# A change to a kernel

A Trainium2 kernel in Tile for eight cores. Each change is traced through the code before it is run; then its result is given, and at the end why.

## The inputs

From the reference program:

~~~python
D_MODEL = 2048
BATCH = 1
SEQ = 256
DEPTH = 1
MEM_LEN = 256
CONV_WIDTH = 1024
CONV_K = 31
SSM_WIDTH = 1024
SSM_GROUP = 16
SSM_GROUPS = SSM_WIDTH // SSM_GROUP
SSM_STATE = 64
XA_HEADS = 4
XA_HEAD_DIM = D_MODEL // XA_HEADS
D_FF = 5632
FFN_K = 3
EPS = 1e-6
DT_MIN = 1e-3
DT_MAX = 1e-1
IN_COLS = 2 * CONV_WIDTH + SSM_WIDTH + 2 * D_MODEL
kernel_name = "griffin_gated_conformer_s5_hybrid"
~~~

The reference program's inputs, by name, type and shape, before any split over the cores:

~~~text
x: bfloat16 [1, 256, 2048]
mem: bfloat16 [1, 256, 2048]
mix_norm_g: bfloat16 [1, 2048]
w_in: bfloat16 [1, 2048, 7168]
conv_dw_w: bfloat16 [1, 31, 1024]
conv_dw_b: bfloat16 [1, 1024]
conv_ln_g: bfloat16 [1, 1024]
conv_ln_b: bfloat16 [1, 1024]
conv_w_pw: bfloat16 [1, 1024, 2048]
ssm_a_re: bfloat16 [1, 64, 64]
ssm_a_im: bfloat16 [1, 64, 64]
ssm_log_dt: bfloat16 [1, 64]
ssm_b_re: bfloat16 [1, 64, 64, 16]
ssm_b_im: bfloat16 [1, 64, 64, 16]
ssm_c_re: bfloat16 [1, 64, 16, 64]
ssm_c_im: bfloat16 [1, 64, 16, 64]
ssm_d: bfloat16 [1, 1024]
ssm_w_glu: bfloat16 [1, 1024, 4096]
w_out: bfloat16 [1, 2048, 2048]
xa_norm_g: bfloat16 [1, 2048]
mem_norm_g: bfloat16 [1, 2048]
xa_w_q: bfloat16 [1, 2048, 2048]
xa_w_kv: bfloat16 [1, 2048, 4096]
xa_w_o: bfloat16 [1, 2048, 2048]
ffn_norm_g: bfloat16 [1, 2048]
ffn_w_up: bfloat16 [1, 2048, 11264]
ffn_dw_w: bfloat16 [1, 3, 11264]
ffn_w_down: bfloat16 [1, 5632, 2048]
final_norm_g: bfloat16 [2048]
~~~

## The kernel

This version passes the check below. Parts that the changes do not touch are left out, as marked.

~~~python
import math
from concourse import mybir
import concourse.bass as bass
from concourse.masks import make_identity
BF = mybir.dt.bfloat16
F = mybir.dt.float32
H = mybir.dt.float16
A = mybir.AluOpType
ACT = mybir.ActivationFunctionType
X = mybir.AxisListType.X
AX = ("core_a", "core_b", "hbm")
G = [list(range(8))]
EPS = 1e-6
MAGIC = 12582912.0
TWO_PI = 6.2831845
S5 = 86016
GW = 123648
HC = 135936
def input_shard_spec():
    return {
        "mem": (None, None, AX),
        "xa_norm_g": (None, AX),
# ... lines 23 to 42 left out
def kernel(tc, ins, outs):
    nc = tc.nc
    V, S, T, P, SY = nc.vector, nc.scalar, nc.tensor, nc.gpsimd, nc.sync
    sync_dep = mybir.DependencyInfo(mybir.DependencyClass.Sync, mybir.DependencyReason.DATA)
    pid = SY.partition_id()
# ... lines 48 to 53 left out
    ):
        def sb(shape, dt, name):
            return pool.tile(shape, dt, name=name)
        def ob(shape, dt, name, off):
            return ov.tile(shape, dt, name=name, offset=off)
        def bank(name, dt=F):
            n = 512 if dt == F else 1024
            return pp.tile([128, n], dt, name=name, tag="bank")
        chain = []
        def wload(out, in_, depth=2):
            d = SY.dma_start(out=out, in_=in_)
            if len(chain) >= depth:
                tc.add_manual_dep(d.ins, chain[-depth].ins.name, sync_dep, reason="pace weights")
            chain.append(d)
            return d
        def wloads(tile, src, parts=2):
            n = tile.shape[1] // parts
            for i in range(parts):
                wload(tile[:, i * n : (i + 1) * n], src[:, i * n : (i + 1) * n])
        def exchange(moves):
            with tc.collective(replica_groups=G, shared_outs=[m[0] for m in moves], sems=1) as cc:
                (r,) = cc.sems
                tot = 0
                for dst, src, kw in moves:
                    tot += cc.remote_dma_broadcast_einops(dst, src, remote_sem=r, **kw)
                cc.wait_inc(r, tot, acquire=[m[0] for m in moves])
# ... lines 80 to 88 left out
        onb = sb([128, 1], BF, "onb")
        V.memset(onb[:], 1.0)
        dmy = sb([128, 1], F, "dmy")
        SY.dma_start(out=xs[:, :, 0:512], in_=xv[:, :, 0:512])
        S.dma_start(out=vecg[:], in_=ins["mix_norm_g"][0].rearrange("(r c) -> r c", c=128))
        SY.dma_start(out=xs[:, :, 512:1024], in_=xv[:, :, 512:1024])
        S.activation(dmy[:], onb[:], ACT.Exp)
        S.dma_start(out=ldt[:], in_=ins["ssm_log_dt"][0].rearrange("(j g) -> j g", g=2))
        SY.dma_start(out=xs[:, :, 1024:1536], in_=xv[:, :, 1024:1536])
        S.dma_start(out=vecs[0:4, :], in_=ins["ssm_a_re"][0].rearrange("(j g) p -> j (g p)", g=2))
        SY.dma_start(out=xs[:, :, 1536:2048], in_=xv[:, :, 1536:2048])
        S.dma_start(out=vecs[4:8, :], in_=ins["ssm_a_im"][0].rearrange("(j g) p -> j (g p)", g=2))
        wv = ins["w_in"][0].rearrange("(k p) c -> p k c", p=128)
        win = ob([128, 16, 896], BF, "win", 0)
        w_ssm, w_ca, w_cb, w_ga, w_gb = (win[:, :, 0:128], win[:, :, 128:256], win[:, :, 256:384], win[:, :, 384:640], win[:, :, 640:896])
        wloads(w_ssm, wv[:, :, bass.ds(2048 + pid * 128, 128)])
        S.dma_start(out=vecs[8:39, :], in_=ins["conv_dw_w"][0])
        for i, nm in enumerate(("ssm_b_re", "ssm_b_im")):
            S.dma_start(out=Bn[:, i], in_=ins[nm][0].rearrange("(j g) p h -> (g p) j h", g=2))
        XAG, MEG, FFG, DWB, SSD, LNG, LNB = 0, 2, 4, 6, 7, 8, 9
        SY.dma_start(out=ms[:], in_=ins["mem"][0].rearrange("(a p) d -> p a d", p=128))
# ... lines 110 to 113 left out
        SY.dma_start(out=xo[:], in_=xv[:, :, bass.ds(pid * 256, 256)])
# ... lines 115 to 127 left out
        idf = sb([128, 128], F, "idf")
# ... lines 129 to 142 left out
        on8 = sb([8, 1], F, "on8")
# ... lines 144 to 153 left out
        idh = sb([128, 128], H, "idh")
# ... lines 155 to 157 left out
        with nc.allow_low_precision("0/1 mask"):
            V.tensor_reduce(mask8[:], idf[:].rearrange("p (g h) -> p g h", h=16), X, A.add)
            V.tensor_reduce(mg2[:], idf[:].rearrange("p (g h) -> p g h", h=64), X, A.add)
        def rsqrt_cols(dst, src, scale):
            V.tensor_scalar(dst, src, scale, EPS, A.mult, A.add)
            P.tensor_tensor(dst, dst, nhalf[0 : dst.shape[0], 0 : dst.shape[1]], A.pow)
        def bcast_cols(col, name, eng=None):
            ps = bank("bc_" + name)
            for a in range(2):
                T.matmul(ps[:, a * 128 : (a + 1) * 128], col[:, a : a + 1].to_broadcast([128, 128]), idf[:], start=True, stop=True)
            t = sb([128, 256], F, "rb_" + name)
            (S.copy if eng is None else eng.tensor_copy)(t[:], ps[:, 0:256])
            return t
        def rstd_bcast(es, name, eng=None):
            ps = bank("ps_" + name)
            for a in range(2):
                T.matmul(ps[:, a : a + 1], es[:, a * 128 : (a + 1) * 128], on8[:], start=True, stop=True)
            col = sb([128, 2], F, "col_" + name)
            rsqrt_cols(col[:], ps[:, 0:2], 1.0 / 2048)
            return bcast_cols(col, name, eng)
        def sumsq_row(sq, name):
            ps = bank("sq_" + name)
            for c in range(2):
                T.matmul(ps[0:1, 0:256], onb[:], sq[:, c, :], start=c == 0, stop=c == 1)
            st = sb([1, 256], F, "st_" + name)
            V.tensor_copy(st[:], ps[0:1, 0:256])
            return st
        def vec_T(src, n, name, copy=True):
            ps = bank("pv_" + name, BF)
            T.transpose(ps[:, 0:n], src[:, :], idb[0:n, 0:n])
            t = sb([128, n], F, "vT_" + name)
            if not copy:
                return t, ps
            V.tensor_copy(t[:], ps[:, 0:n])
            return t
        def proj(w, src, col, ps):
            for k in range(16):
                T.matmul(ps, w[:, k, col : col + 128], src[:, k // 2, k % 2, :], start=k == 0, stop=k == 15)
# ... lines 196 to 199 left out
        dt_, ar, u1, mg, phi, cs, sn, t1, t2, nr, ni, den, zr, zi, k1, fr, k2, t3, t4, mdt = (sc[:, i] for i in range(20))
        def x_chunk(q):
            ptx = bank(f"ptx{q}", BF)
            pv = ptx[:].rearrange("p (k t) -> p k t", k=4)
            for k in range(4):
                for a in range(2):
                    T.transpose(pv[:, k, a * 128 : (a + 1) * 128], xs[:, a, (q * 4 + k) * 128 : (q * 4 + k + 1) * 128], idb[:])
            for k in range(4):
                kc = q * 4 + k
                V.tensor_scalar(xall[:, kc // 2, kc % 2], pv[:, k], vG[:, kc : kc + 1], None, A.mult)
        def x_sq(q2):
            for a in range(2):
                jk = ob([128, 1024], BF, "jk", HC + a * 2048)
                S.activation(jk[:], xs[:, a, q2 * 1024 : (q2 + 1) * 1024], ACT.Square, accum_out=xsq[:, a * 2 + q2 : a * 2 + q2 + 1])
# ... lines 214 to 216 left out
        dgw = ob([128, 31, 128], BF, "dgw", S5 + 29696)
        def dgw_part(k0, k1_):
            P.tensor_tensor(dgw[:, k0:k1_], idb[:].unsqueeze(1).to_broadcast([128, k1_ - k0, 128]), dw2[:, k0:k1_].unsqueeze(2).to_broadcast([128, k1_ - k0, 128]), A.mult)
        def frac(out, u, tmp):
            V.tensor_scalar(tmp, u, MAGIC, MAGIC, A.add, A.subtract)
            V.tensor_tensor(out, u, tmp, A.subtract)
# ... lines 223 to 237 left out
        V.tensor_tensor(mdt, dt_, ar, A.mult)
        V.tensor_scalar(u1, u1, 1.0 / (2 * math.pi), None, A.mult)
        x_chunk(3)
        S.activation(mg, mdt, ACT.Exp)
        x_sq(1)
        frac(phi, u1, k1)
        V.tensor_scalar(t3, phi, 0.25, None, A.add)
        frac(fr, t3, k2)
        V.tensor_tensor(t1, ar, ar, A.mult)
        V.tensor_tensor(t2, ai, ai, A.mult)
        for i in range(2):
            for g in range(2):
                V.tensor_tensor(bd[:, i].rearrange("p (j x) -> p j x", x=160)[:, :, g * 16 : g * 16 + 16], Bn[:, i], mg2[:, g : g + 1].unsqueeze(2).to_broadcast([128, 4, 16]), A.mult)
        V.tensor_tensor(den, t1, t2, A.add)
        V.reciprocal(den, den)
        dgw_part(0, 8)
# ... lines 254 to 258 left out
        S.activation(sn, phi, ACT.Sin, scale=TWO_PI)
        S.activation(cs, fr, ACT.Sin, scale=TWO_PI)
        us = sb([128, 256], H, "us")
        pu = bank("pu")
        proj(w_ssm, xall, 0, pu[:, 0:256])
        ang = ob([128, 4, 256], F, "ang", S5 + 4096)
        kk = ob([128, 4, 256], F, "kk", S5 + 8192)
        tc_ = ob([128, 4, 256], BF, "tc_", S5)
        ts_ = ob([128, 4, 256], BF, "ts_", S5 + 2048)
        hs = ob([128, 4, 256], H, "hs", S5 + 12288 + 2560)
        def table(jp):
            js = slice(2 * jp, 2 * jp + 2)
            for j in (2 * jp, 2 * jp + 1):
                V.tensor_scalar(ang[:, j], tix[:], phi[:, j : j + 1], None, A.mult)
            V.tensor_scalar(kk[:, js], ang[:, js], MAGIC, MAGIC, A.add, A.subtract)
            V.tensor_tensor(kk[:, js], ang[:, js], kk[:, js], A.subtract)
            S.activation(hs[:, js], kk[:, js], ACT.Sin, scale=TWO_PI / 2)
            S.activation(hs[:, js], hs[:, js], ACT.Square, scale=math.sqrt(2.0))
            S.activation(ts_[:, js], kk[:, js], ACT.Sin, scale=TWO_PI)
        table(0)
        rx_ = bcast_cols(xcol, "x", V)
        pwb = bank("pwb", BF)
        for i in range(2):
            for j in range(4):
                T.transpose(pwb[:, (i * 4 + j) * 128 : (i * 4 + j + 1) * 128], bd[:, i, j * 128 : (j + 1) * 128], idb[:])
        WB = ob([128, 8, 128], BF, "WB", S5 + 24576)
        S.activation(WB[:].rearrange("p a b -> p (a b)"), pwb[:], ACT.Copy)
        V.tensor_tensor(us[:], pu[:, 0:256], rx_[:], A.mult)
        table(1)
        vP = vec_T(vecp, 10, "p")
        pt = bank("pt_m", BF)
        ptv = pt[:, 0:512].rearrange("p (c t) -> p c t", c=2)
        for c in range(2):
            for a in range(2):
                T.transpose(ptv[:, c, a * 128 : (a + 1) * 128], ms[:, a, c * 128 : (c + 1) * 128], idb[:])
        zin = ob([128, 2, 4, 256], BF, "zin", S5 + 8192)
        zz = ob([128, 2, 4, 256], BF, "zz", S5 + 12288)
        bu = ob([128, 2, 4, 256], BF, "bu", S5 + 4096)
        tm = ob([128, 4, 4, 256], BF, "tm", S5 + 16384)
        for jp in range(2):
            for i in range(2):
                pb = bank(f"pb{jp}{i}")
                for j in range(2):
                    T.matmul(pb[:, j * 256 : (j + 1) * 256], WB[:, i * 4 + jp * 2 + j, :], us[:], start=True, stop=True)
                S.activation(bu[:, i, 2 * jp : 2 * jp + 2].rearrange("p j t -> p (j t)"), pb[:], ACT.Copy)
        xg = sb([128, 2, 256], H, "xg_m")
        for c in range(2):
            V.tensor_scalar(xg[:, c], ptv[:, c], vP[:, MEG + c : MEG + c + 1], None, A.mult)
        sq = sb([128, 2, 256], BF, "sqt_m")
        S.activation(sq[:], ptv, ACT.Square)
        for jp in range(2):
            js = slice(2 * jp, 2 * jp + 2)
            V.tensor_scalar(tc_[:, js], hs[:, js], -1.0, 1.0, A.mult, A.add)
        dgd = sb([128, 128], BF, "dgd")
        def s5_in(jp):
            js = slice(2 * jp, 2 * jp + 2)
            V.tensor_tensor(tm[:, 0, js], bu[:, 0, js], tc_[:, js], A.mult)
            V.tensor_tensor(tm[:, 3, js], bu[:, 0, js], ts_[:, js], A.mult)
            V.tensor_tensor(tm[:, 1, js], bu[:, 1, js], ts_[:, js], A.mult)
            V.tensor_tensor(tm[:, 2, js], bu[:, 1, js], tc_[:, js], A.mult)
            V.tensor_tensor(zin[:, 0, js], tm[:, 0, js], tm[:, 1, js], A.add)
            V.tensor_tensor(zin[:, 1, js], tm[:, 2, js], tm[:, 3, js], A.subtract)
        def s5_scan(jp):
            for j in (2 * jp, 2 * jp + 1):
                for i in range(2):
                    V.tensor_tensor_scan(zz[:, i, j], mg[:, j : j + 1].to_broadcast([128, 256]), zin[:, i, j], 0.0, A.mult, A.add)
        def s5_out(jp):
            js = slice(2 * jp, 2 * jp + 2)
            V.tensor_tensor(tm[:, 0, js], zz[:, 0, js], tc_[:, js], A.mult)
            V.tensor_tensor(tm[:, 1, js], zz[:, 1, js], ts_[:, js], A.mult)
            V.tensor_tensor(tm[:, 2, js], zz[:, 0, js], ts_[:, js], A.mult)
            V.tensor_tensor(tm[:, 3, js], zz[:, 1, js], tc_[:, js], A.mult)
        s5_in(0)
        pcb = bank("pcb")
        proj(w_cb, xall, 0, pcb[:, 0:256])
        cb = sb([128, 256], F, "cb")
        V.tensor_tensor(cb[:], pcb[:, 0:256], rx_[:], A.mult)
        S.activation(cb[:], cb[:], ACT.Tanh, scale=0.5)
        psm = bank("sq_m")
        for c in range(2):
            T.matmul(psm[0:1, 0:256], onb[:], sq[:, c, :], start=c == 0, stop=c == 1)
        st = sb([1, 256], F, "st_m")
        S.activation(st[:], psm[0:1, 0:256], ACT.Copy)
        mall = ob([128, 8, 2, 256], H, "all_m", 77824)
        es_m = sb([8, 256], F, "es_m")
# ... lines 344 to 351 left out
        V.tensor_tensor(ca[:], pca[:, 0:256], rx_[:], A.mult)
        V.scalar_tensor_tensor(hp[:, 30:286], cb[:], 1.0, ca[:], A.add, A.mult)
        gt = sb([128, 2, 2, 256], F, "gt")
        def gate(i, w, c):
            pg = bank(f"pg{i}{c}")
            proj(w, xall, c * 128, pg[:, 0:256])
            V.tensor_tensor(gt[:, i, c], pg[:, 0:256], rx_[:], A.mult)
            S.activation(gt[:, i, c], gt[:, i, c], ACT.Tanh, scale=0.5)
        pwc = bank("pwc", BF)
        cdv = cd[:].rearrange("p i g s -> p i (g s)")
        for i in range(2):
            for j in range(4):
                T.transpose(pwc[:, (i * 4 + j) * 128 : (i * 4 + j + 1) * 128], cdv[:, i, j * 128 : (j + 1) * 128], idb[:])
        WCr = ob([128, 2, 4, 128], BF, "WCr", HC + 10240)
        S.activation(WCr[:].rearrange("p i j c -> p (i j c)"), pwc[:], ACT.Copy)
        P.tensor_tensor(ni, mg, sn, A.mult)
        P.tensor_tensor(nr, mg, cs, A.mult)
# ... lines 369 to 377 left out
        WC = ob([128, 12, 128], BF, "WC", S5 + 26624)
# ... lines 379 to 388 left out
        P.tensor_tensor(wct[:, 1], WCr[:, 1], zrb, A.mult)
        P.tensor_tensor(WC[:, 4:8], wct[:, 0], wct[:, 1], A.add)
        V.tensor_scalar(dgd[:], idb[:], vP[:, SSD : SSD + 1], None, A.mult)
        s5_out(0)
        gate(0, w_ga, 0)
        pcv = bank("pcv")
        for k in range(31):
            T.matmul(pcv[:, 0:256], dgw[:, k], hp[:, k : k + 256], start=k == 0, stop=k == 30)
        s5_in(1)
        s5_scan(1)
        gate(0, w_ga, 1)
        hc = sb([128, 256], H, "hc")
        V.tensor_scalar(hc[:], pcv[:, 0:256], vP[:, DWB : DWB + 1], None, A.add)
        hsq = sb([128, 256], BF, "hsq")
        S.activation(hsq[:], hc[:], ACT.Square)
        phs = bank("phs")
        T.matmul(phs[0:1, 0:256], onh[:], hc[:], start=True, stop=True)
        T.matmul(phs[0:1, 256:512], onb[:], hsq[:], start=True, stop=True)
        hst = sb([1, 512], F, "hst")
        S.activation(hst[:], phs[0:1, :], ACT.Copy)
        hes = sb([8, 512], F, "hes")
        exchange([(hes[:], hst[:], dict(repeat="R p f -> S (R p) f"))])
        V.tensor_tensor(tm[:, 0, 2:4], zz[:, 0, 2:4], tc_[:, 2:4], A.mult)
        V.tensor_tensor(tm[:, 1, 2:4], zz[:, 1, 2:4], ts_[:, 2:4], A.mult)
        V.tensor_tensor(tm[:, 2, 2:4], zz[:, 0, 2:4], ts_[:, 2:4], A.mult)
        V.tensor_tensor(tm[:, 3, 2:4], zz[:, 1, 2:4], tc_[:, 2:4], A.mult)
        py = bank("py")
        T.matmul(py[:, 0:256], dgd[:], us[:], start=True, stop=False)
        for j in range(4):
            for q, w in enumerate((0, 8, 4, 4)):
                T.matmul(py[:, 0:256], WC[:, w + j, :], tm[:, q, j], start=False, stop=(j == 3 and q == 3))
        y = sb([128, 256], H, "y")
        S.activation(y[:], py[:, 0:256], ACT.Gelu_apprx_tanh)
        S.activation(dmy[:], onb[:], ACT.Silu)
        yall = ob([128, 8, 256], H, "yall", HC + 4096)
        exchange([(yall[:], y[:], dict(repeat="R p f -> S p R f"))])
        rm_ = rstd_bcast(es_m, "m", V)
        gate(1, w_gb, 0)
        d3 = sb([3, 11, 128], BF, "d3")
        d3f = d3[:].rearrange("k t c -> k (t c)")
        for src, dst, n in ((0, 0, 704), (5632 + 640, 704, 64), (5632, 768, 640)):
            SY.dma_start(out=d3f[:, dst : dst + n], in_=ins["ffn_dw_w"][0, :, bass.ds(src + pid * 704, n)])
        gq = sb([4, 512], BF, "gq")
        SY.dma_start(out=gq[:], in_=ins["final_norm_g"].rearrange("(q f) -> q f", q=4))
        wout = ob([128, 16, 256], BF, "wout", S5)
        wloads(wout, ins["w_out"][0].rearrange("(k p) c -> p k c", p=128))
        wloads(wkv[:, :, 256:512], kvv[:, :, bass.ds(2048 + pid * 256, 256)])
        wo = ob([128, 16, 256], BF, "wo", S5 + 8192)
        wloads(wo, ins["xa_w_o"][0].rearrange("(k p) c -> p k c", p=128))
        kvT = sb([128, 2, 2, 256], H, "kvT")
        KA = ob([128, 8, 2, 256], H, "KA", 45056)
        VA = ob([128, 8, 2, 256], H, "VA", 45056 + 8192)
        def kv_proj(i, c):
            pk = bank(f"pk{i}{c}")
            proj(wkv, mall, i * 256 + c * 128, pk[:, 0:256])
            V.tensor_tensor(kvT[:, i, c], pk[:, 0:256], rm_[:], A.mult)
        kvT = sb([128, 2, 2, 256], H, "kvT")
        KA = ob([128, 8, 2, 256], H, "KA", 45056)
        VA = ob([128, 8, 2, 256], H, "VA", 45056 + 8192)
        def kv_proj(i, c):
            pk = bank(f"pk{i}{c}")
            proj(wkv, mall, i * 256 + c * 128, pk[:, 0:256])
            V.tensor_tensor(kvT[:, i, c], pk[:, 0:256], rm_[:], A.mult)
        phc = bank("phc")
        for a in range(4):
            T.matmul(phc[:, a : a + 1], hes[:, a * 128 : (a + 1) * 128], on8k[:], start=True, stop=True)
        lc = sb([128, 8], F, "lc")
        S.activation(lc[:, 4:6], phc[:, 0:2], ACT.Square)
        V.scalar_tensor_tensor(lc[:, 2:4], lc[:, 4:6], -1.0, phc[:, 2:4], A.mult, A.add)
        V.tensor_scalar(lc[:, 2:4], lc[:, 2:4], 0.0, EPS, A.max, A.add)
        P.tensor_tensor(lc[:, 2:4], lc[:, 2:4], nhalf[:], A.pow)
        V.tensor_tensor(lc[:, 6:8], phc[:, 0:2], lc[:, 2:4], A.mult)
# ... lines 461 to 474 left out
        yb = ob([128, 2, 256], F, "yb", S5 + 18432)
        ya = ob([128, 2, 256], F, "ya", S5 + 16384)
        mix = sb([128, 2, 256], H, "mix")
        mall2 = ob([128, 2, 8, 256], H, "mall2", 69632)
        for c in range(2):
# ... lines 480 to 484 left out
            for r in range(8):
                T.matmul(pga[:, 0:256], wgl[:, r, c * 128 : (c + 1) * 128], yall[:, r], start=r == 0, stop=r == 7)
            V.scalar_tensor_tensor(yb[:, c], tgb[:, c], 1.0, pga[:, 0:256], A.add, A.mult)
            V.scalar_tensor_tensor(yb[:, c], gt[:, 1, c], 1.0, yb[:, c], A.add, A.mult)
            pya = bank(f"pya{c}")
            for r in range(8):
                T.matmul(pya[:, 0:256], wpw[:, r, c * 128 : (c + 1) * 128], hl[:, r], start=r == 0, stop=r == 7)
            V.scalar_tensor_tensor(ya[:, c], gt[:, 0, c], 1.0, pya[:, 0:256], A.add, A.mult)
            V.scalar_tensor_tensor(mix[:, c], yb[:, c], 0.5, ya[:, c], A.mult, A.add)
            exchange([(mall2[:, c], mix[:, c], dict(repeat="R p f -> S p R f"))])
        pxo = bank("pxo", BF)
        pxv = pxo[:, 0:512].rearrange("p (c t) -> p c t", c=2)
# ... lines 497 to 499 left out
        xT = sb([128, 2, 256], BF, "xT")
        S.activation(xT[:], pxv, ACT.Copy)
        WqT = ob([128, 16, 2, 128], BF, "WqT", 45056 + 16384)
        for q in range(4):
# ... lines 504 to 509 left out
        for hp_ in range(2):
            for kt in range(2):
                pm = bank(f"pm{kt}{hp_}")
                for hh in range(2):
                    h = hp_ * 2 + hh
                    for d in range(4):
                        T.matmul(pm[:, hh * 256 : (hh + 1) * 256], WqT[:, h * 4 + d, kt, :], KA[:, h * 2 + d // 2, d % 2, :], start=d == 0, stop=d == 3)
                S.activation(Mt[:, kt, hp_ * 512 : (hp_ + 1) * 512], pm[:], ACT.Copy, scale=512 ** -0.5)
        upv = ins["ffn_w_up"][0].rearrange("(k p) c -> p k c", p=128)
        wupa = ob([128, 16, 640], BF, "wupa", 0)
        for k2_ in range(8):
            ks = slice(k2_ * 2, k2_ * 2 + 2)
            wload(wupa[:, ks], upv[:, ks, bass.ds(pid * 704, 640)])
        x2 = ob([128, 2, 256], F, "x2", GW + 0)
        x2g = ob([128, 2, 256], H, "x2g", GW + 2048)
        sq2 = ob([128, 2, 256], BF, "sq2", GW + 3072)
        pw0 = [bank("pwo0"), bank("pwo1")]
        for c in range(2):
            for m in range(2):
                for r in range(8):
                    T.matmul(pw0[m][:, 0:256], wout[:, 2 * r + c, m * 128 : (m + 1) * 128], mall2[:, c, r], start=(c == 0 and r == 0), stop=(c == 1 and r == 7))
        for m in range(2):
            V.scalar_tensor_tensor(x2[:, m], pw0[m][:, 0:256], 0.5, xT[:, m], A.mult, A.add)
# ... lines 533 to 557 left out
        pe = sb([128, 256], F, "pe")
        S.activation(pe[:], pa[:, 0:256], ACT.Exp, bias=sm[:, 3:4], scale=sm[:, 1:2], accum_out=sm[:, 4:5])
        V.reciprocal(sm[:, 5:6], sm[:, 4:5])
        ph = sb([128, 256], H, "ph")
        V.tensor_scalar(ph[:], pe[:], sm[:, 5:6], None, A.mult)
        ppt = bank("ppt", H)
        for mt in range(2):
            T.transpose(ppt[:, mt * 128 : (mt + 1) * 128], ph[:, mt * 128 : (mt + 1) * 128], idh[:])
        PT = sb([128, 2, 128], H, "PT")
        V.tensor_copy(PT[:].rearrange("p m t -> p (m t)"), ppt[:, 0:256])
        PA = ob([128, 4, 2, 2, 128], H, "PA", S5 + 14336 + 8192 + 8320)
        exchange([(PA[:].rearrange("p h a m t -> p (h a) m t"), PT[:], dict(repeat="R p m t -> S p R m t"))])
        pd3 = bank("pd3", BF)
        for t in range(11):
            T.transpose(pd3[:, t * 4 : t * 4 + 3], d3[:, t, :], idb[0:3, 0:3])
        dw3 = sb([128, 11, 4], F, "dw3")
        V.tensor_copy(dw3[:, :, 0:3], pd3[:, 0:44].rearrange("p (t k) -> p t k", k=4)[:, :, 0:3])
        sel4 = sb([4, 4, 16], BF, "sel4")
        V.tensor_copy(sel4[:], idf[0:4, 0:4].unsqueeze(2).to_broadcast([4, 4, 16]))
        pgf = bank("pgf")
        T.matmul(pgf[0:64, :], sel4[:].rearrange("q b p -> q (b p)"), gq[:], start=True, stop=True)
        gF = ob([64, 512], F, "gF", HC + 14336)
        S.activation(gF[:], pgf[0:64, :], ACT.Copy)
        idg = sb([64, 16], F, "idg")
        V.tensor_reduce(idg[:], idf[0:64, 0:64].rearrange("k (q p) -> k p q", q=4), X, A.add)
        tokm = sb([64, 4, 16], F, "tokm")
        V.tensor_scalar(tokm[:], idg[:].unsqueeze(1).to_broadcast([64, 4, 16]), 1.0 / 2048, None, A.mult)
        VO = ob([128, 8, 256], H, "VO", 77824 + 4096)
        for h in range(4):
            pvo = bank(f"pvo{h}")
            for mt in range(2):
                for d in range(4):
                    T.matmul(pvo[:, mt * 256 : (mt + 1) * 256], VA[:, h * 2 + d // 2, d % 2, mt * 128 : (mt + 1) * 128], wo[:, h * 4 + d, :], start=d == 0, stop=d == 3)
            (S.copy if h % 2 == 0 else V.tensor_copy)(VO[:, h * 2 : h * 2 + 2].rearrange("p m c -> p (m c)"), pvo[:])
        wupb = ob([128, 16, 768], BF, "wupb", 20480)
        wload(wupb[:, :, 0:64], upv[:, :, bass.ds(pid * 704 + 640, 64)])
        wload(wupb[:, :, 64:128], upv[:, :, bass.ds(5632 + 640 + pid * 704, 64)])
        for k2_ in range(8):
            ks = slice(k2_ * 2, k2_ * 2 + 2)
            wload(wupb[:, ks, 128:768], upv[:, ks, bass.ds(5632 + pid * 704, 640)])
        wdn = ob([128, 6, 2048], BF, "wdn", 45056)
        wload(wdn[0:64, 5], ins["ffn_w_down"][0, 640:704])
        for k in range(5):
            for c in range(2):
                wload(wdn[:, k, c * 1024 : (c + 1) * 1024], ins["ffn_w_down"][0, k * 128 : (k + 1) * 128, c * 1024 : (c + 1) * 1024])
        x3 = ob([128, 2, 256], F, "x3", GW + 4096)
        x3g = ob([128, 2, 256], BF, "x3g", GW + 6144)
        x3h = ob([128, 2, 256], H, "x3h", GW + 7168)
        sq3 = ob([128, 2, 256], BF, "sq3", GW + 8192)
        x3a = ob([128, 2, 8, 256], BF, "x3a", S5)
        for c in range(2):
            px = bank(f"px{c}")
            for hm in range(8):
                T.matmul(px[:, 0:256].rearrange("p (a t) -> p a t", a=2), VO[:, hm, c * 128 : (c + 1) * 128], PA[:, hm // 2, :, hm % 2, :], start=hm == 0, stop=hm == 7)
            V.tensor_tensor(x3[:, c], px[:, 0:256], x2[:, c], A.add)
            V.tensor_scalar(x3g[:, c], x3[:, c], vP[:, FFG + c : FFG + c + 1], None, A.mult)
            S.activation(sq3[:, c], x3[:, c], ACT.Square)
            exchange([(x3a[:, c], x3g[:, c], dict(repeat="R p f -> S p R f"))])
        st3 = sumsq_row(sq3, "x3")
        es3 = sb([8, 256], F, "es3")
        exchange([(es3[:], st3[:], dict(repeat="R p f -> S (R p) f"))])
        V.tensor_copy(x3h[:], x3[:])
        px3 = bank("px3", H)
        x3t = ob([128, 2, 256], H, "x3t", GW + 9216)
        for a in range(2):
            for c in range(2):
                T.transpose(px3[:, (a * 2 + c) * 128 : (a * 2 + c + 1) * 128], x3h[:, c].rearrange("p (i a) -> p a i", a=2)[:, a], idh[:])
        S.activation(x3t[:].rearrange("p a c -> p (a c)"), px3[:, 0:512], ACT.Copy)
        act = ob([128, 6, 256], BF, "act", S5 + 8192)
        sg = ob([128, 6, 256], BF, "sg", S5 + 11264)
        val5 = sb([64, 256], BF, "val5")
        r3 = None
        for n, j in enumerate((0, 1, 2, 3, 4, 5, 6, 7, 8, 9, 10)):
            pj = bank(f"pj{j}")
            wj = wupa[:, :, j * 128 : (j + 1) * 128] if j < 5 else wupb[:, :, (j - 5) * 128 : (j - 4) * 128]
            for c in range(2):
                for r in range(8):
# ... lines 635 to 639 left out
            cv = pool.tile([128, 256], F, name="cv", tag="cv", bufs=2)
            V.tensor_scalar(cv[:], ub[:, 2:258], dw3[:, j, 2 : 3], None, A.mult)
            V.scalar_tensor_tensor(cv[:], ub[:, 1:257], dw3[:, j, 1 : 2], cv[:], A.mult, A.add)
            V.scalar_tensor_tensor(cv[:], ub[:, 0:256], dw3[:, j, 0 : 1], cv[:], A.mult, A.add)
            if j < 5:
                S.activation(sg[:, j], cv[:], ACT.Silu)
            elif j == 5:
                S.activation(sg[0:64, 5], cv[0:64], ACT.Silu)
                V.tensor_copy(val5[:], cv[64:128])
                V.tensor_tensor(act[0:64, 5], sg[0:64, 5], val5[:], A.mult)
            else:
                V.tensor_tensor(act[:, j - 6], sg[:, j - 6], cv[:], A.mult)
        part = ob([128, 2, 2048], H, "part", 69632)
        frx = ob([64, 2, 8, 512], H, "frx", 69632 + 8192)
        fall = ob([64, 2, 8, 512], BF, "fall", 0)
        order = (5, 0, 1, 2, 3, 4)
        def down(a):
            pf = [bank(f"pf{a}{q}") for q in range(4)]
            for n, j in enumerate(order):
                kk_ = 64 if j == 5 else 128
                for q in range(4):
                    T.matmul(pf[q][:], act[0:kk_, j].rearrange("p (i a) -> p a i", a=2)[:, a], wdn[0:kk_, j, q * 512 : (q + 1) * 512], start=n == 0, stop=n == 5)
            for q in range(4):
                (V.tensor_copy if q % 2 == 0 else S.copy)(part[:, a, q * 512 : (q + 1) * 512], pf[q][:])
            own = part[:, a, bass.ds(pidv * 256, 256)]
            V.tensor_tensor(own, own, x3t[:, a], A.add)
            exchange([(frx[:, a], part[:, a], dict(rearrange="R (S p) (q f) -> S (q p) R f", sizes=dict(p=16, q=4)))])
        ov_ = outs[0][0].rearrange("(s p a) (q f) -> a q p s f", s=8, a=2, q=4)
        def finish_half(a):
            pz = bank(f"pz{a}")
            for r in range(8):
                T.matmul(pz[0:64, :], idh[0:64, 0:64], frx[:, a, r], start=r == 0, stop=r == 7)
            fs = sb([64, 4], F, f"fs{a}")
            junk = pool.tile([64, 512], BF, name="junk", tag="junk", bufs=1)
            S.activation(junk[:], pz[0:64, :], ACT.Square, accum_out=fs[:, 0:1])
            pn = bank(f"pn{a}")
            T.matmul(pn[0:64, 0:1], tokm[:].rearrange("k q p -> k (q p)"), fs[:, 0:1], start=True, stop=True)
            rsqrt_cols(fs[:, 2:3], pn[0:64, 0:1], 1.0)
            fo = sb([64, 512], BF, f"fo{a}")
            V.scalar_tensor_tensor(fo[:], pz[0:64, :], fs[:, 2:3], gF[:], A.mult, A.mult)
            exchange([(fall[:, a], fo[:], dict(repeat="R p f -> S p R f"))])
            for q in range(4):
                SY.dma_start(out=ov_[a, q], in_=fall[q * 16 : q * 16 + 16, a])
        down(0)
        down(1)
        finish_half(0)
        finish_half(1)
~~~

## The check

Each version is built for the chip and then run in the instruction-level simulator with its race detector on. The run must end, and the outputs must be finite and agree with the reference within bounds. A version can fail by a data race, a semaphore race, a deadlock, NaN or inf, wrong values, a read of memory that it has not written, or a refusal by the build. The simulator fills memory that was never written with NaN and refuses most reads of bytes that still belong to an earlier tile. Tile gives a tile its slot at its first write; tiles of one tag take their slots in the order in which the code first writes them, while other ready work may be reordered; a deadlock over slots is found when the kernel is built.

## Change 1, to the kernel above

~~~diff
--- before.py
+++ after.py
@@ -60,8 +60,10 @@
             n = 512 if dt == F else 1024
             return pp.tile([128, n], dt, name=name, tag="bank")
         chain = []
-        def wload(out, in_, depth=2):
+        def wload(out, in_, depth=2, after=None):
             d = SY.dma_start(out=out, in_=in_)
+            if after is not None:
+                tc.add_manual_dep(d.ins, after.ins.name, sync_dep, reason="leave the queue to an exchange")
             if len(chain) >= depth:
                 tc.add_manual_dep(d.ins, chain[-depth].ins.name, sync_dep, reason="pace weights")
             chain.append(d)
@@ -166,7 +168,7 @@
             for a in range(2):
                 T.matmul(ps[:, a * 128 : (a + 1) * 128], col[:, a : a + 1].to_broadcast([128, 128]), idf[:], start=True, stop=True)
             t = sb([128, 256], F, "rb_" + name)
-            (S.copy if eng is None else eng.tensor_copy)(t[:], ps[:, 0:256])
+            (S.copy if eng is None or eng is S else eng.tensor_copy)(t[:], ps[:, 0:256])
             return t
         def rstd_bcast(es, name, eng=None):
             ps = bank("ps_" + name)
@@ -238,8 +240,8 @@
         V.tensor_tensor(mdt, dt_, ar, A.mult)
         V.tensor_scalar(u1, u1, 1.0 / (2 * math.pi), None, A.mult)
         x_chunk(3)
+        x_sq(1)
         S.activation(mg, mdt, ACT.Exp)
-        x_sq(1)
         frac(phi, u1, k1)
         V.tensor_scalar(t3, phi, 0.25, None, A.add)
         frac(fr, t3, k2)
@@ -262,20 +264,23 @@
         pu = bank("pu")
         proj(w_ssm, xall, 0, pu[:, 0:256])
         ang = ob([128, 4, 256], F, "ang", S5 + 4096)
-        kk = ob([128, 4, 256], F, "kk", S5 + 8192)
+        kk = ob([128, 4, 256], F, "kk", HC + 5120)
         tc_ = ob([128, 4, 256], BF, "tc_", S5)
         ts_ = ob([128, 4, 256], BF, "ts_", S5 + 2048)
-        hs = ob([128, 4, 256], H, "hs", S5 + 12288 + 2560)
+        hs = ob([128, 4, 256], H, "hs", HC + 12288)
         def table(jp):
             js = slice(2 * jp, 2 * jp + 2)
             for j in (2 * jp, 2 * jp + 1):
                 V.tensor_scalar(ang[:, j], tix[:], phi[:, j : j + 1], None, A.mult)
             V.tensor_scalar(kk[:, js], ang[:, js], MAGIC, MAGIC, A.add, A.subtract)
             V.tensor_tensor(kk[:, js], ang[:, js], kk[:, js], A.subtract)
+        def table_act(jp):
+            js = slice(2 * jp, 2 * jp + 2)
             S.activation(hs[:, js], kk[:, js], ACT.Sin, scale=TWO_PI / 2)
             S.activation(hs[:, js], hs[:, js], ACT.Square, scale=math.sqrt(2.0))
             S.activation(ts_[:, js], kk[:, js], ACT.Sin, scale=TWO_PI)
         table(0)
+        table_act(0)
         rx_ = bcast_cols(xcol, "x", V)
         pwb = bank("pwb", BF)
         for i in range(2):
@@ -295,21 +300,16 @@
         zz = ob([128, 2, 4, 256], BF, "zz", S5 + 12288)
         bu = ob([128, 2, 4, 256], BF, "bu", S5 + 4096)
         tm = ob([128, 4, 4, 256], BF, "tm", S5 + 16384)
+        pbs = [bank(f"pb{n}") for n in range(4)]
         for jp in range(2):
             for i in range(2):
-                pb = bank(f"pb{jp}{i}")
                 for j in range(2):
-                    T.matmul(pb[:, j * 256 : (j + 1) * 256], WB[:, i * 4 + jp * 2 + j, :], us[:], start=True, stop=True)
-                S.activation(bu[:, i, 2 * jp : 2 * jp + 2].rearrange("p j t -> p (j t)"), pb[:], ACT.Copy)
-        xg = sb([128, 2, 256], H, "xg_m")
-        for c in range(2):
-            V.tensor_scalar(xg[:, c], ptv[:, c], vP[:, MEG + c : MEG + c + 1], None, A.mult)
-        sq = sb([128, 2, 256], BF, "sqt_m")
-        S.activation(sq[:], ptv, ACT.Square)
+                    T.matmul(pbs[jp * 2 + i][:, j * 256 : (j + 1) * 256], WB[:, i * 4 + jp * 2 + j, :], us[:], start=True, stop=True)
         for jp in range(2):
-            js = slice(2 * jp, 2 * jp + 2)
-            V.tensor_scalar(tc_[:, js], hs[:, js], -1.0, 1.0, A.mult, A.add)
-        dgd = sb([128, 128], BF, "dgd")
+            for i in range(2):
+                (V.tensor_copy if jp == 0 and i == 1 else S.copy)(bu[:, i, 2 * jp : 2 * jp + 2].rearrange("p j t -> p (j t)"), pbs[jp * 2 + i][:])
+            if jp == 0:
+                table_act(1)
         def s5_in(jp):
             js = slice(2 * jp, 2 * jp + 2)
             V.tensor_tensor(tm[:, 0, js], bu[:, 0, js], tc_[:, js], A.mult)
@@ -328,7 +328,15 @@
             V.tensor_tensor(tm[:, 1, js], zz[:, 1, js], ts_[:, js], A.mult)
             V.tensor_tensor(tm[:, 2, js], zz[:, 0, js], ts_[:, js], A.mult)
             V.tensor_tensor(tm[:, 3, js], zz[:, 1, js], tc_[:, js], A.mult)
+        V.tensor_scalar(tc_[:, 0:2], hs[:, 0:2], -1.0, 1.0, A.mult, A.add)
         s5_in(0)
+        xg = sb([128, 2, 256], H, "xg_m")
+        for c in range(2):
+            V.tensor_scalar(xg[:, c], ptv[:, c], vP[:, MEG + c : MEG + c + 1], None, A.mult)
+        sq = sb([128, 2, 256], BF, "sqt_m")
+        S.activation(sq[:], ptv, ACT.Square)
+        V.tensor_scalar(tc_[:, 2:4], hs[:, 2:4], -1.0, 1.0, A.mult, A.add)
+        dgd = sb([128, 128], BF, "dgd")
         pcb = bank("pcb")
         proj(w_cb, xall, 0, pcb[:, 0:256])
         cb = sb([128, 256], F, "cb")
@@ -357,6 +365,7 @@
             proj(w, xall, c * 128, pg[:, 0:256])
             V.tensor_tensor(gt[:, i, c], pg[:, 0:256], rx_[:], A.mult)
             S.activation(gt[:, i, c], gt[:, i, c], ACT.Tanh, scale=0.5)
+        gate(0, w_ga, 0)
         pwc = bank("pwc", BF)
         cdv = cd[:].rearrange("p i g s -> p i (g s)")
         for i in range(2):
@@ -390,10 +399,12 @@
         P.tensor_tensor(WC[:, 4:8], wct[:, 0], wct[:, 1], A.add)
         V.tensor_scalar(dgd[:], idb[:], vP[:, SSD : SSD + 1], None, A.mult)
         s5_out(0)
-        gate(0, w_ga, 0)
         pcv = bank("pcv")
         for k in range(31):
             T.matmul(pcv[:, 0:256], dgw[:, k], hp[:, k : k + 256], start=k == 0, stop=k == 30)
+        pme = bank("pme")
+        for a in range(2):
+            T.matmul(pme[:, a : a + 1], es_m[:, a * 128 : (a + 1) * 128], on8[:], start=True, stop=True)
         s5_in(1)
         s5_scan(1)
         gate(0, w_ga, 1)
@@ -401,6 +412,8 @@
         V.tensor_scalar(hc[:], pcv[:, 0:256], vP[:, DWB : DWB + 1], None, A.add)
         hsq = sb([128, 256], BF, "hsq")
         S.activation(hsq[:], hc[:], ACT.Square)
+        colm = sb([128, 2], F, "colm")
+        rsqrt_cols(colm[:], pme[:, 0:2], 1.0 / 2048)
         phs = bank("phs")
         T.matmul(phs[0:1, 0:256], onh[:], hc[:], start=True, stop=True)
         T.matmul(phs[0:1, 256:512], onb[:], hsq[:], start=True, stop=True)
@@ -422,14 +435,12 @@
         S.activation(dmy[:], onb[:], ACT.Silu)
         yall = ob([128, 8, 256], H, "yall", HC + 4096)
         exchange([(yall[:], y[:], dict(repeat="R p f -> S p R f"))])
-        rm_ = rstd_bcast(es_m, "m", V)
-        gate(1, w_gb, 0)
         d3 = sb([3, 11, 128], BF, "d3")
         d3f = d3[:].rearrange("k t c -> k (t c)")
         for src, dst, n in ((0, 0, 704), (5632 + 640, 704, 64), (5632, 768, 640)):
             SY.dma_start(out=d3f[:, dst : dst + n], in_=ins["ffn_dw_w"][0, :, bass.ds(src + pid * 704, n)])
-        gq = sb([4, 512], BF, "gq")
-        SY.dma_start(out=gq[:], in_=ins["final_norm_g"].rearrange("(q f) -> q f", q=4))
+        gq = sb([8, 256], BF, "gq")
+        SY.dma_start(out=gq[:], in_=ins["final_norm_g"].rearrange("(q f) -> q f", q=8))
         wout = ob([128, 16, 256], BF, "wout", S5)
         wloads(wout, ins["w_out"][0].rearrange("(k p) c -> p k c", p=128))
         wloads(wkv[:, :, 256:512], kvv[:, :, bass.ds(2048 + pid * 256, 256)])
@@ -449,6 +460,8 @@
             pk = bank(f"pk{i}{c}")
             proj(wkv, mall, i * 256 + c * 128, pk[:, 0:256])
             V.tensor_tensor(kvT[:, i, c], pk[:, 0:256], rm_[:], A.mult)
+        rm_ = bcast_cols(colm, "m", S)
+        gate(1, w_gb, 0)
         phc = bank("phc")
         for a in range(4):
             T.matmul(phc[:, a : a + 1], hes[:, a * 128 : (a + 1) * 128], on8k[:], start=True, stop=True)
@@ -490,7 +503,7 @@
             for r in range(8):
                 T.matmul(pya[:, 0:256], wpw[:, r, c * 128 : (c + 1) * 128], hl[:, r], start=r == 0, stop=r == 7)
             V.scalar_tensor_tensor(ya[:, c], gt[:, 0, c], 1.0, pya[:, 0:256], A.add, A.mult)
-            V.scalar_tensor_tensor(mix[:, c], yb[:, c], 0.5, ya[:, c], A.mult, A.add)
+            mix_i = V.scalar_tensor_tensor(mix[:, c], yb[:, c], 0.5, ya[:, c], A.mult, A.add)
             exchange([(mall2[:, c], mix[:, c], dict(repeat="R p f -> S p R f"))])
         pxo = bank("pxo", BF)
         pxv = pxo[:, 0:512].rearrange("p (c t) -> p c t", c=2)
@@ -519,7 +532,7 @@
         wupa = ob([128, 16, 640], BF, "wupa", 0)
         for k2_ in range(8):
             ks = slice(k2_ * 2, k2_ * 2 + 2)
-            wload(wupa[:, ks], upv[:, ks, bass.ds(pid * 704, 640)])
+            wload(wupa[:, ks], upv[:, ks, bass.ds(pid * 704, 640)], after=mix_i if k2_ == 0 else None)
         x2 = ob([128, 2, 256], F, "x2", GW + 0)
         x2g = ob([128, 2, 256], H, "x2g", GW + 2048)
         sq2 = ob([128, 2, 256], BF, "sq2", GW + 3072)
@@ -564,7 +577,7 @@
         for mt in range(2):
             T.transpose(ppt[:, mt * 128 : (mt + 1) * 128], ph[:, mt * 128 : (mt + 1) * 128], idh[:])
         PT = sb([128, 2, 128], H, "PT")
-        V.tensor_copy(PT[:].rearrange("p m t -> p (m t)"), ppt[:, 0:256])
+        pt_i = V.tensor_copy(PT[:].rearrange("p m t -> p (m t)"), ppt[:, 0:256])
         PA = ob([128, 4, 2, 2, 128], H, "PA", S5 + 14336 + 8192 + 8320)
         exchange([(PA[:].rearrange("p h a m t -> p (h a) m t"), PT[:], dict(repeat="R p m t -> S p R m t"))])
         pd3 = bank("pd3", BF)
@@ -572,16 +585,16 @@
             T.transpose(pd3[:, t * 4 : t * 4 + 3], d3[:, t, :], idb[0:3, 0:3])
         dw3 = sb([128, 11, 4], F, "dw3")
         V.tensor_copy(dw3[:, :, 0:3], pd3[:, 0:44].rearrange("p (t k) -> p t k", k=4)[:, :, 0:3])
-        sel4 = sb([4, 4, 16], BF, "sel4")
-        V.tensor_copy(sel4[:], idf[0:4, 0:4].unsqueeze(2).to_broadcast([4, 4, 16]))
+        sel8 = sb([8, 16, 8], BF, "sel8")
+        V.tensor_copy(sel8[:], idf[0:8, 0:8].unsqueeze(1).to_broadcast([8, 16, 8]))
         pgf = bank("pgf")
-        T.matmul(pgf[0:64, :], sel4[:].rearrange("q b p -> q (b p)"), gq[:], start=True, stop=True)
-        gF = ob([64, 512], F, "gF", HC + 14336)
-        S.activation(gF[:], pgf[0:64, :], ACT.Copy)
-        idg = sb([64, 16], F, "idg")
-        V.tensor_reduce(idg[:], idf[0:64, 0:64].rearrange("k (q p) -> k p q", q=4), X, A.add)
-        tokm = sb([64, 4, 16], F, "tokm")
-        V.tensor_scalar(tokm[:], idg[:].unsqueeze(1).to_broadcast([64, 4, 16]), 1.0 / 2048, None, A.mult)
+        T.matmul(pgf[:, 0:256], sel8[:].rearrange("q p b -> q (p b)"), gq[:], start=True, stop=True)
+        gF = ob([128, 256], F, "gF", HC + 14336)
+        S.activation(gF[:], pgf[:, 0:256], ACT.Copy)
+        idg = sb([128, 16], F, "idg")
+        V.tensor_reduce(idg[:], idf[:].rearrange("k (p q) -> k p q", q=8), X, A.add)
+        tokm = sb([128, 16, 8], F, "tokm")
+        V.tensor_scalar(tokm[:], idg[:].unsqueeze(2).to_broadcast([128, 16, 8]), 1.0 / 2048, None, A.mult)
         VO = ob([128, 8, 256], H, "VO", 77824 + 4096)
         for h in range(4):
             pvo = bank(f"pvo{h}")
@@ -590,16 +603,13 @@
                     T.matmul(pvo[:, mt * 256 : (mt + 1) * 256], VA[:, h * 2 + d // 2, d % 2, mt * 128 : (mt + 1) * 128], wo[:, h * 4 + d, :], start=d == 0, stop=d == 3)
             (S.copy if h % 2 == 0 else V.tensor_copy)(VO[:, h * 2 : h * 2 + 2].rearrange("p m c -> p (m c)"), pvo[:])
         wupb = ob([128, 16, 768], BF, "wupb", 20480)
-        wload(wupb[:, :, 0:64], upv[:, :, bass.ds(pid * 704 + 640, 64)])
+        wload(wupb[:, :, 0:64], upv[:, :, bass.ds(pid * 704 + 640, 64)], after=pt_i)
         wload(wupb[:, :, 64:128], upv[:, :, bass.ds(5632 + 640 + pid * 704, 64)])
-        for k2_ in range(8):
+        def wupb_part(k2_, after=None):
             ks = slice(k2_ * 2, k2_ * 2 + 2)
-            wload(wupb[:, ks, 128:768], upv[:, ks, bass.ds(5632 + pid * 704, 640)])
-        wdn = ob([128, 6, 2048], BF, "wdn", 45056)
-        wload(wdn[0:64, 5], ins["ffn_w_down"][0, 640:704])
-        for k in range(5):
-            for c in range(2):
-                wload(wdn[:, k, c * 1024 : (c + 1) * 1024], ins["ffn_w_down"][0, k * 128 : (k + 1) * 128, c * 1024 : (c + 1) * 1024])
+            wload(wupb[:, ks, 128:768], upv[:, ks, bass.ds(5632 + pid * 704, 640)], after=after)
+        wupb_part(0)
+        wupb_part(1)
         x3 = ob([128, 2, 256], F, "x3", GW + 4096)
         x3g = ob([128, 2, 256], BF, "x3g", GW + 6144)
         x3h = ob([128, 2, 256], H, "x3h", GW + 7168)
@@ -613,16 +623,32 @@
             V.tensor_scalar(x3g[:, c], x3[:, c], vP[:, FFG + c : FFG + c + 1], None, A.mult)
             S.activation(sq3[:, c], x3[:, c], ACT.Square)
             exchange([(x3a[:, c], x3g[:, c], dict(repeat="R p f -> S p R f"))])
-        st3 = sumsq_row(sq3, "x3")
+        pq3 = bank("pq3")
+        for c in range(2):
+            T.matmul(pq3[0:1, 0:256], onb[:], sq3[:, c, :], start=c == 0, stop=c == 1)
+        st3 = sb([1, 256], F, "st_x3")
+        st_i = S.activation(st3[:], pq3[0:1, 0:256], ACT.Copy)
         es3 = sb([8, 256], F, "es3")
         exchange([(es3[:], st3[:], dict(repeat="R p f -> S (R p) f"))])
-        V.tensor_copy(x3h[:], x3[:])
+        for k2_ in range(2, 8):
+            wupb_part(k2_, st_i if k2_ == 2 else None)
+        wdn = ob([128, 6, 2048], BF, "wdn", 45056)
+        wload(wdn[0:64, 5], ins["ffn_w_down"][0, 640:704])
+        for k in range(5):
+            for c in range(2):
+                wload(wdn[:, k, c * 1024 : (c + 1) * 1024], ins["ffn_w_down"][0, k * 128 : (k + 1) * 128, c * 1024 : (c + 1) * 1024])
+        for c in range(2):
+            V.tensor_copy(x3h[:, c].rearrange("p (a s t) -> p s a t", a=2, s=8), x3[:, c].rearrange("p (s a t) -> p s a t", s=8, a=2))
         px3 = bank("px3", H)
         x3t = ob([128, 2, 256], H, "x3t", GW + 9216)
         for a in range(2):
             for c in range(2):
-                T.transpose(px3[:, (a * 2 + c) * 128 : (a * 2 + c + 1) * 128], x3h[:, c].rearrange("p (i a) -> p a i", a=2)[:, a], idh[:])
+                T.transpose(px3[:, (a * 2 + c) * 128 : (a * 2 + c + 1) * 128], x3h[:, c, a * 128 : (a + 1) * 128], idh[:])
         S.activation(x3t[:].rearrange("p a c -> p (a c)"), px3[:, 0:512], ACT.Copy)
+        def perm(ap):
+            return ap.rearrange("p (a s t) -> p s a t", a=2, s=8)
+        def nat(ap):
+            return ap.rearrange("p (s a t) -> p s a t", s=8, a=2)
         act = ob([128, 6, 256], BF, "act", S5 + 8192)
         sg = ob([128, 6, 256], BF, "sg", S5 + 11264)
         val5 = sb([64, 256], BF, "val5")
@@ -646,40 +672,42 @@
             elif j == 5:
                 S.activation(sg[0:64, 5], cv[0:64], ACT.Silu)
                 V.tensor_copy(val5[:], cv[64:128])
-                V.tensor_tensor(act[0:64, 5], sg[0:64, 5], val5[:], A.mult)
+                V.tensor_tensor(perm(act[0:64, 5]), nat(sg[0:64, 5]), nat(val5[:]), A.mult)
             else:
-                V.tensor_tensor(act[:, j - 6], sg[:, j - 6], cv[:], A.mult)
+                V.tensor_tensor(perm(act[:, j - 6]), nat(sg[:, j - 6]), nat(cv[:]), A.mult)
         part = ob([128, 2, 2048], H, "part", 69632)
-        frx = ob([64, 2, 8, 512], H, "frx", 69632 + 8192)
-        fall = ob([64, 2, 8, 512], BF, "fall", 0)
+        frx = ob([128, 2, 8, 256], H, "frx", 69632 + 8192)
+        fall = ob([128, 2, 8, 256], BF, "fall", 0)
         order = (5, 0, 1, 2, 3, 4)
         def down(a):
             pf = [bank(f"pf{a}{q}") for q in range(4)]
             for n, j in enumerate(order):
                 kk_ = 64 if j == 5 else 128
                 for q in range(4):
-                    T.matmul(pf[q][:], act[0:kk_, j].rearrange("p (i a) -> p a i", a=2)[:, a], wdn[0:kk_, j, q * 512 : (q + 1) * 512], start=n == 0, stop=n == 5)
+                    T.matmul(pf[q][:], act[0:kk_, j, a * 128 : (a + 1) * 128], wdn[0:kk_, j, q * 512 : (q + 1) * 512], start=n == 0, stop=n == 5)
             for q in range(4):
                 (V.tensor_copy if q % 2 == 0 else S.copy)(part[:, a, q * 512 : (q + 1) * 512], pf[q][:])
             own = part[:, a, bass.ds(pidv * 256, 256)]
             V.tensor_tensor(own, own, x3t[:, a], A.add)
-            exchange([(frx[:, a], part[:, a], dict(rearrange="R (S p) (q f) -> S (q p) R f", sizes=dict(p=16, q=4)))])
-        ov_ = outs[0][0].rearrange("(s p a) (q f) -> a q p s f", s=8, a=2, q=4)
+            exchange([(frx[:, a], part[:, a], dict(rearrange="R (S p) (q f) -> S (p q) R f", sizes=dict(p=16, q=8)))])
+        ov_ = outs[0][0].rearrange("(s a p) (q f) -> a (p q) s f", s=8, a=2, q=8)
         def finish_half(a):
-            pz = bank(f"pz{a}")
-            for r in range(8):
-                T.matmul(pz[0:64, :], idh[0:64, 0:64], frx[:, a, r], start=r == 0, stop=r == 7)
-            fs = sb([64, 4], F, f"fs{a}")
-            junk = pool.tile([64, 512], BF, name="junk", tag="junk", bufs=1)
-            S.activation(junk[:], pz[0:64, :], ACT.Square, accum_out=fs[:, 0:1])
+            f4 = ob([128, 4, 256], H, "f4", S5 + 22528 + a * 6144)
+            f2 = ob([128, 2, 256], H, "f2", S5 + 24576 + a * 6144)
+            fz = ob([128, 256], F, "fz", S5 + 25600 + a * 6144)
+            V.tensor_tensor(f4[:], frx[:, a, 0:4], frx[:, a, 4:8], A.add)
+            V.tensor_tensor(f2[:], f4[:, 0:2], f4[:, 2:4], A.add)
+            V.tensor_tensor(fz[:], f2[:, 0], f2[:, 1], A.add)
+            fs = sb([128, 4], F, f"fs{a}")
+            junk = ob([128, 256], BF, "junk", S5 + 26624 + a * 6144)
+            S.activation(junk[:], fz[:], ACT.Square, accum_out=fs[:, 0:1])
             pn = bank(f"pn{a}")
-            T.matmul(pn[0:64, 0:1], tokm[:].rearrange("k q p -> k (q p)"), fs[:, 0:1], start=True, stop=True)
-            rsqrt_cols(fs[:, 2:3], pn[0:64, 0:1], 1.0)
-            fo = sb([64, 512], BF, f"fo{a}")
-            V.scalar_tensor_tensor(fo[:], pz[0:64, :], fs[:, 2:3], gF[:], A.mult, A.mult)
+            T.matmul(pn[:, 0:1], tokm[:].rearrange("k p q -> k (p q)"), fs[:, 0:1], start=True, stop=True)
+            rsqrt_cols(fs[:, 2:3], pn[:, 0:1], 1.0)
+            fo = ob([128, 256], BF, f"fo{a}", S5 + 27136 + a * 6144)
+            V.scalar_tensor_tensor(fo[:], fz[:], fs[:, 2:3], gF[:], A.mult, A.mult)
             exchange([(fall[:, a], fo[:], dict(repeat="R p f -> S p R f"))])
-            for q in range(4):
-                SY.dma_start(out=ov_[a, q], in_=fall[q * 16 : q * 16 + 16, a])
+            SY.dma_start(out=ov_[a], in_=fall[:, a])
         down(0)
         down(1)
         finish_half(0)
~~~

### Trace

1. Hunks in order.
- `wload` gains `after`. `bcast_cols` accepts `eng is S`.
- `x_sq(1)` goes ahead of the `mg` Exp.
- `kk` moves to HC+5120 and `hs` to HC+12288. `table` is split into `table` and `table_act`.
- Four banks `pbs` are taken together. One evacuation goes to V, and `table_act(1)` runs between the pairs.
- `tc_` is computed in halves; `xg`, `sq` and `dgd` follow `s5_in(0)`.
- `gate(0, w_ga, 0)` moves up. `pme`/`colm` replace the front of `rstd_bcast(es_m)`. `rm_` and `gate(1, w_gb, 0)` move down.
- `gq`, `sel8`, `gF`, `idg`, `tokm` take a (16 tokens × 8 column groups) layout.
- Weight loads hang on `mix_i`, `pt_i`, `st_i`; part of `wupb` and all of `wdn` come later.
- `x3h`, `act` take a permuted token order. `frx`, `fall`, `ov_` are reshaped. `finish_half` sums on V, with scratch at S5+22528.

2. Can the `after` edges close a cycle? `mix_i` is the c=1 instruction left by the loop, traced before `wupa`. `pt_i` precedes the first `wupb` load and `st_i` precedes part 2. Each edge points to an earlier instruction, as the pacing edge `chain[-depth]` does. `mix` does not read `wupa`; `PT` does not read `wupb`; `st3` needs `sq3`, from `VO`, `PA`, `x2`, and none of these needs wupb parts 2 to 7 or `wdn`. Parts 0 and 1 wait only on `pt_i` and pacing. No cycle is visible.

3. Where do `kk` and `hs` land? `kk` is 4*256*4 = 4096 bytes, HC+5120 to HC+9216. `hs` is 2048 bytes, HC+12288 to HC+14336. Printed neighbours: `jk` ends at HC+4096, `WCr` is HC+10240 to 12288, `gF` starts at HC+14336. `yall` (HC+4096 to 8192) overlaps `kk`, but the last read of `kk` is in `table_act(1)`, traced well before the exchange of `yall`. Tiles at HC in unprinted lines cannot be checked.

4. Is `ang` still needed when `bu` takes S5+4096? The last reader of `ang` is the second V operation in `table(1)`, which stays before the `bu` copies. The delayed `table_act(1)` reads only `kk`. So `bu` displaces a finished tile.

5. Table halves. jp=0: `table_act(0)` writes `hs[:, 0:2]` and `ts_[:, 0:2]`, then `tc_[:, 0:2]` is formed, then `s5_in(0)` reads 0:2 of `bu`, `tc_`, `ts_`. jp=1: `table_act(1)` fills 2:4, and `tc_[:, 2:4]` is written before `s5_in(1)`. All `bu` slices are written: (0,0) S, (0,1) V, (1,0) S, (1,1) S. V may read PSUM and write bf16 to SBUF.

6. Do four `pbs` banks exhaust the slots? The skill's PSUM page gives 8 banks. `pt_m` is held until `xg` and `sq`, because they moved; with `pbs` that is five. `pu`, `bc_x`, `pwb` and `pv_p` have their readers traced before. No new tile of the tag is needed between `pbs` and the readers of `pt_m`: `pcb` comes after `sq`. Every bank of `pbs` has a reader that needs no later bank.

7. `pme`: two fp32 matmuls into columns 0 and 1, each its own group, so the second clearing the bits loses no sum. `colm` is read by `bcast_cols(colm, "m", S)`. P touches only `dst` and `nhalf` in SBUF; V does the PSUM read. The exchange filling `es_m` is in the lines left out after its declaration. While `pme` is held, the gate bank and `phs` have independent releases; `colm` depends on nothing later.

8. Is `rm_` bound when used? `kv_proj` is a closure over it and its printed definitions do not call it; `rm_` is assigned before `phc`. Calls can only be in unprinted lines after that. `gate(1, w_gb, 0)` reads `win` at 0 to 28672; the printed loads between the two places write `wout` and `wo` above S5, and `wkv`, whose place is not printed. `gate(0, w_ga, 0)` uses `gt` and `rx_`, both earlier. `dgd` is written before `py`.

9. Gain layout. `gq[q, f]` is 8×256 = 2048 elements. `sel8[q, p, b]` is 1 where q = b, so `pgf[p*8+b, f] = gq[b, f]`. `idg[k, p]` is 1 where k//8 = p; `tokm` sums the 8 partitions of a token and divides by 2048. For partition 0 this is k=0..7; for 67, k=64..71; for 127, k=120..127. Correct for partition = p*8+q.

10. Token order. `perm` index is a*128+s*16+t; `nat` index is s*32+a*16+t. Row s*16+t of half a is therefore token s*32+a*16+t. First: a=0,s=0,t=0 is token 0. Middle: a=1,s=3,t=5 is row 53, token 117. Last: a=1,s=7,t=15 is token 255. `x3h` uses the same two views, so `x3t[:, a]` aligns with `part[:, a]`. `ov_` is `(s a p)`, token s*32+a*16+p: the same map.

11. Are the views legal? `perm` has partition plus [16,8],[128,2],[1,16], three free dims. The Trainium skill describes the tensor_tensor layout as three 3-D patterns with partitions carried separately, so it fits. `nat` is contiguous. `sg[0:64,5]` and `val5` both start at partition 0.

12. The `frx` exchange: source rows (S p), columns (q f), p=16, q=8, into partitions p*8+q. Destination is [128, 8, 256], matching 16*8 by R=8 by 256. Does it step partitions in a later dimension? For one R the destination order p,q,f is 128 consecutive partitions by 256, and the source is 16 partitions by [256,8],[1,256]; both can keep partitions in dim 0. How the helper lowers it is not printed, so this remains a residual risk.

13. Output: in `ov_[a]`, p has stride 2048 and q stride 256, so (p q) is one dim of 128 with stride 256. `fall[:, a]` is [128, 8, 256] with R = s. Shapes and meaning agree.

14. Scratch in `finish_half`. a=0: f4 22528–24576, f2 to 25600, fz to 26624, junk to 27136, fo to 27648 above S5. a=1 runs 28672 to 33792. `PA` at S5+30848 to 34944 is overlapped, last read in the `px` matmuls, long before. `act` and `sg` end at S5+14336. `frx` shrinks to 77824–86016, over `VO`, whose readers are also done. `wdn` fills 45056–69632 after `VA` was read, and `part` begins at 69632.

15. Sum and accuracy: slots 0..3 plus 4..7, then 0,1 plus 2,3, then the final pair into fp32. All eight slots are counted once. Two levels round to fp16, a small error beside the bf16 weights. These are elementwise adds, not reductions. `fz`, `fs`, `gF` are all [128, …] and written before `fo`. `nhalf[0:128, 0:1]` lies in the tile used whole with `lc[:, 2:4]`.

16. Weighing. No printed line gives a fault. The riskiest new access is the `frx` exchange; its size and order match, through `dict(p=16, q=8)` against `[128, 2, 8, 256]`. Next is `kk` over unprinted HC tiles; printed neighbours leave the range free. The forecast is a pass.

Verdict before the run: it passes the check (chance of passing: 79 in 100).

### Result

The version passed the check.

## Why change 1 passed

A near version deadlocked:

~~~text
concourse.bass_interp.DeadlockException: Deadlock detected!
Tile tm_370 (needed by I-391, InstTensorTensor from kernel.py::315) is waiting for a slot of tag 'offset=102400 bytes=8192 bufs=1 align_bytes=32' of pool 'ov' (bufs=1); live tiles on the bytes of that tag's free slots: hs_329.
Tile wout_639 (needed by I-640, InstDMACopy from kernel.py::64) is waiting for a slot of tag 'offset=86016 bytes=8192 bufs=1 align_bytes=32' of pool 'ov' (bufs=1); live tiles on the bytes of that tag's free slots: bu_369, tc__327, ts__328.
If tiles on the same bytes must be live at the same time, give one of them other bytes, for example with offset= or a larger ring window.
[cut]
~~~

From that version to this one:

~~~diff
--- before.py
+++ after.py
@@ -265,8 +265,8 @@
         proj(w_ssm, xall, 0, pu[:, 0:256])
         ang = ob([128, 4, 256], F, "ang", S5 + 4096)
-        kk = ob([128, 4, 256], F, "kk", S5 + 8192)
+        kk = ob([128, 4, 256], F, "kk", HC + 5120)
         tc_ = ob([128, 4, 256], BF, "tc_", S5)
         ts_ = ob([128, 4, 256], BF, "ts_", S5 + 2048)
-        hs = ob([128, 4, 256], H, "hs", S5 + 12288 + 2560)
+        hs = ob([128, 4, 256], H, "hs", HC + 12288)
         def table(jp):
             js = slice(2 * jp, 2 * jp + 2)
~~~

The order could most easily have broken around `hs`. The change leaves half of its reads for later: `V.tensor_scalar(tc_[:, 2:4], hs[:, 2:4], ...)` now stands after `s5_in(0)`, whose first instruction is the first write of `tm`.

With `hs` at `S5 + 12288 + 2560` it covers S5+14848 to S5+16896. `tm` starts at S5+16384, so the two share 512 bytes. The near version's message says this: `tm_370` waits for offset 102400 (86016+16384), and the live tile there is `hs_329`. A tile gets its slot at its first write, so `tm` waits for a release that needs the later read of `hs`. Likely that read stands behind the blocked write on the Vector engine; the message does not name it. The wait of `wout` on `bu`, `tc_` and `ts_` likely follows from this one.

`hs = ob([128, 4, 256], H, "hs", HC + 12288)` ends at HC+14336, clear of `tm`, and clear of `WCr` below and `gF` above. Before the change the overlap was harmless: both `tc_` halves were formed before `s5_in(0)`.

The `kk` move is not needed by this message: its last readers, in `table_act(1)`, precede the first write of `zin`.

On a chip. No chip run of this version is shown, and a pass in the simulator leaves that open.

The trace in hindsight. Step 3 decided most: it places `hs` at HC+12288 to 14336 with free printed neighbours. Step 5 gives the order of the halves, but no step tests `hs` against `tm`, so the real risk is closed without being named.

Step 2, "wait only on `pt_i` and pacing", is false: `wupb` covers 20480 to 45056 and `win` reaches 28672, so its first write also needs that slot released.

Step 4, "the second V operation in `table(1)`", is false: two `ang` writes come first, so the last reader is the fourth. Its "reads only `kk`" is false too: the Square in `table_act(1)` reads `hs`.

Step 8's list of the printed loads between the two places is incomplete: the loads of `d3` and `gq` also stand there, into tiles of another pool than `win`.

Step 16, "printed neighbours leave the range free", is false for `kk`: as step 3 itself says, `yall` shares its bytes, from HC+5120 to HC+8192. Only the order of the accesses keeps the two apart.

Steps 3, 7 and 8 rest partly on left-out lines; step 12 leaves the helper's lowering open. The pass settles these doubts for the simulator.

To carry over. When a change moves a read of a fixed-offset tile to a later place, check every tile first written in between for overlapping bytes, down to a partial overlap of a few hundred bytes.
